# A change to a kernel

A Trainium2 kernel in Tile. Each change is traced through the code before it is run; then its result is given, and at the end why.

## The inputs

From the reference program:

~~~python
D_MODEL = 2048
BATCH = 1
SEQ = 256
DEPTH = 2
EPS = 1e-6
MLA_HEADS = 8
Q_LORA_RANK = 512
KV_LORA_RANK = 512
QK_NOPE_DIM = 128
QK_ROPE_DIM = 64
QK_HEAD_DIM = QK_NOPE_DIM + QK_ROPE_DIM
V_HEAD_DIM = 128
ROPE_THETA = 10000.0
Q_BLOCK = 128
MLA_KV_IN = KV_LORA_RANK + QK_ROPE_DIM
CONV_GROUPS = 8
CONV_GROUP_WIDTH = 64
CONV_CHANNELS = CONV_GROUPS * CONV_GROUP_WIDTH
CONV_WIDTH = 31
GDN_HEADS = 4
GDN_K_DIM = 128
GDN_V_DIM = 128
GDN_SHORT_CONV = 5
GDN_CHUNK = 64
GDN_QK_W = GDN_HEADS * GDN_K_DIM
GDN_V_W = GDN_HEADS * GDN_V_DIM
D_IN = Q_LORA_RANK + MLA_KV_IN + 2 * CONV_CHANNELS + 2 * GDN_QK_W + 2 * GDN_V_W + 4 * GDN_HEADS
D_MIX = MLA_HEADS * V_HEAD_DIM + CONV_CHANNELS + GDN_V_W
D_FF = -(-8 * D_MODEL // (3 * 256)) * 256
kernel_name = "hybrid_mla_conformer_gdn_encoder"
~~~

The reference program's inputs, by name, type and shape:

~~~text
x: float32 [1, 256, 2048]
positions: int32 [1, 256]
pre_mix_norm: float32 [2, 2048]
w_in: float32 [2, 2048, 4176]
q_a_norm: float32 [2, 512]
w_uq: float32 [2, 512, 1536]
kv_a_norm: float32 [2, 512]
w_ukv: float32 [2, 512, 2048]
conv_dw_w: float32 [2, 31, 1, 512]
conv_dw_b: float32 [2, 512]
conv_ln_g: float32 [2, 512]
conv_ln_b: float32 [2, 512]
gdn_conv_w: float32 [2, 5, 1, 1536]
gdn_a_log: float32 [2, 2, 4]
gdn_dt_bias: float32 [2, 2, 4]
gdn_out_norm: float32 [2, 128]
w_out: float32 [2, 2048, 2048]
post_mix_norm: float32 [2, 2048]
pre_ffn_norm: float32 [2, 2048]
w_gate: float32 [2, 2048, 5632]
w_up: float32 [2, 2048, 5632]
w_down: float32 [2, 5632, 2048]
post_ffn_norm: float32 [2, 2048]
~~~

## The kernel

This version passes the check below. Parts that the changes do not touch are left out, as marked.

~~~python
import math
from contextlib import ExitStack
import concourse.bass as bass
import concourse.tile as tile
from concourse import mybir
from concourse.masks import make_identity
from concourse._compat import with_exitstack
F32 = mybir.dt.float32
F32R = mybir.dt.float32r
I32 = mybir.dt.int32
AF = mybir.ActivationFunctionType
ALU = mybir.AluOpType
AX = mybir.AxisListType
P = 128
EPS = 1e-6
DM = 2048
SEQ = 256
NT = 2
DEPTH = 2
DFF = 5632
NH = 8
GH = 4
CONVW = 31
SHORT = 5
ATT_SCALE = 192 ** -0.5
MAGIC = 12582912.0
C_CQ, C_CKV, C_KR, C_A, C_G = 0, 512, 1024, 1088, 1600
C_GQ, C_GK, C_GV, C_GZ, C_AB = 2112, 2624, 3136, 3648, 4160
BUDGET = 1.2
ORDER = "g a gq gk misc gv cq ckv z 0 1 2 3"
SLEEP1 = 2
SLEEP2 = 3
SLEEP3 = 3
PAIRS = 0
_DBG = None
def _dbg(nc, name, ap):
    if _DBG is not None:
        _DBG(nc, name, ap)
@with_exitstack
def kernel_body(
    ctx: ExitStack,
    tc: tile.TileContext,
    x, positions, pre_mix_norm, w_in, q_a_norm, w_uq, kv_a_norm, w_ukv,
    conv_dw_w, conv_dw_b, conv_ln_g, conv_ln_b, gdn_conv_w, gdn_a_log, gdn_dt_bias,
    gdn_out_norm, w_out, post_mix_norm, pre_ffn_norm, w_gate, w_up, w_down,
    post_ffn_norm, inv_freq, out,
):
    nc = tc.nc
    act, dve, pe, pool, sync = nc.scalar, nc.vector, nc.tensor, nc.gpsimd, nc.sync
    const = ctx.enter_context(tc.tile_pool(name="const", bufs=1))
    upool = ctx.enter_context(tc.tile_pool(name="upool", bufs=66))
    wpool = ctx.enter_context(tc.tile_pool(name="wpool", bufs=3))
    small = ctx.enter_context(tc.tile_pool(name="small", bufs=2))
    dram = ctx.enter_context(tc.tile_pool(name="dram", bufs=2, space=bass.MemoryType.DRAM))
    psa = ctx.enter_context(tc.tile_pool(name="psa", bufs=4, space=bass.MemoryType.PSUM))
    psb = ctx.enter_context(tc.tile_pool(name="psb", bufs=4, space=bass.MemoryType.PSUM))
    def U(dt=F32):
        return upool.tile([P, 512], dt, tag="u", name="u")
    def TP():
        return psb.tile([P, 512], F32, tag="tp", name="tp")
    def SM(n, tag=None):
        return small.tile([P, n], F32, tag=tag or f"sm{n}", name="sm")
    def v3(ap, a):
        return ap.rearrange("p (a b) -> p a b", a=a)
    def bc(ap, axis, n):
        ap = ap.unsqueeze(axis)
        shp = list(ap.shape)
        shp[axis] = n
        return ap.broadcast_to(shp)
    xs = const.tile([P, NT, DM], F32, name="xs")
    for c in range(4):
        for t in range(NT):
            sync.dma_start(xs[:, t, c * 512:(c + 1) * 512],
                           x[t * P:(t + 1) * P, c * 512:(c + 1) * 512])
    ident = const.tile([P, P], F32, name="ident")
    make_identity(nc, ident)
    NV = 53
# ... lines 78 to 93 left out
    cols = const.tile([P, 4, P], F32, name="cols")
    vps = TP()
    for i, n in enumerate((NV * DEPTH, 4 * CONVW, 4 * CONVW, 60 * DEPTH)):
        pe.transpose(vps[:, i * P:i * P + n], vrows[0:n, i * P:(i + 1) * P], ident[0:n, 0:n])
        dve.tensor_copy(out=cols[:, i, 0:n], in_=vps[:, i * P:i * P + n])
    def vcol(l, i, c):
        o = voff[(l, i)] + c
        return cols[:, 0, o:o + 1]
    PRE_MIX, PRE_FFN, QA, KVA, LNG, LNB, DWB, ONORM = range(8)
    ones = const.tile([P, P], F32, name="ones")
    pool.memset(ones, 1.0)
    def masked(dst, src, pattern, base, cm):
        pool.affine_select(out=dst, in_=src, pattern=pattern, compare_op=ALU.is_ge, fill=0.0,
                           base=base, channel_multiplier=cm)
    incl = const.tile([P, 2, P], F32, name="incl")
    masked(incl[:, 0], ones, [[1, P]], 0, -1)
    masked(incl[:, 1], ones, [[-1, P]], 0, 1)
    sfx = const.tile([P, 2, P], F32, name="sfx")
    masked(sfx[:, 0], ones, [[-1, P]], -1, 1)
    masked(sfx[:, 1], ones, [[1, P]], -1, -1)
    half = v3(U()[:, 0:256], 2)
    masked(half[:, 0], ones, [[0, P]], 63, -1)
    masked(half[:, 1], ones, [[0, P]], -64, 1)
    cen = const.tile([P, 2, P], F32, name="cen")
    dve.tensor_tensor(out=cen, in0=incl, in1=half, op=ALU.subtract)
    lim = const.tile([P, 2, P], F32, name="lim")
    dve.tensor_scalar(out=lim, in0=incl, scalar1=1e30, scalar2=-1e5, op0=ALU.mult, op1=ALU.add)
    LV = [16, 32, 64]
    lvm = const.tile([P, len(LV), 2, P], F32, name="lvm")
# ... lines 123 to 132 left out
    bdm = const.tile([P, P], F32, name="bdm")
    masked(v3(bdm, 8), v3(ones, 8), [[-16, 8], [0, 16]], 0, 1)
    masked(v3(bdm, 8), v3(bdm, 8), [[16, 8], [0, 16]], 15, -1)
    posi = const.tile([P, NT], I32, name="posi")
    act.dma_start(posi, positions.rearrange("o (t p) -> p (o t)", p=P))
    invb = const.tile([P, 32], F32, name="invb")
    act.dma_start(invb, inv_freq.rearrange("(o n) -> o n", o=1).broadcast_to([P, 32]))
    posf = const.tile([P, NT], F32, name="posf")
# ... lines 141 to 159 left out
    tab = const.tile([P, 2, NT, 32], F32, name="tab")
# ... lines 161 to 176 left out
    alog = const.tile([P, DEPTH, 8], F32, name="alog")
    dtb = const.tile([P, DEPTH, 8], F32, name="dtb")
# ... lines 179 to 181 left out
    ealog = const.tile([P, DEPTH, 8], F32, name="ealog")
    act.activation(out=ealog, in_=alog, func=AF.Exp)
    one_c = ones[:, 0:1]
    def rsqrt(v, mul, eps, n, tag):
        w = SM(n, f"rsw{n}")
        y = SM(n, tag + "y")
        t = SM(n, f"rst{n}")
        dve.tensor_scalar(out=w, in0=v, scalar1=mul, scalar2=eps, op0=ALU.mult, op1=ALU.add)
        dve.tensor_scalar(out=y.bitcast(I32), in0=w.bitcast(I32), scalar1=1, scalar2=None,
                          op0=ALU.logical_shift_right)
        dve.tensor_scalar(out=y.bitcast(I32), in0=y.bitcast(I32), scalar1=-1,
                          scalar2=0x5F3759DF, op0=ALU.mult, op1=ALU.add)
        for _ in range(3):
            dve.tensor_tensor(out=t, in0=y, in1=y, op=ALU.mult)
            dve.scalar_tensor_tensor(out=t, in0=t, scalar=-0.5, in1=w, op0=ALU.mult, op1=ALU.mult)
            dve.scalar_tensor_tensor(out=y, in0=t, scalar=1.5, in1=y, op0=ALU.add, op1=ALU.mult)
        return y
    class Background:
        def __init__(self):
            self.tasks, self.sleep, self.chain = {}, {}, {}
            self.debt = 0.0
        def add(self, name, gen, chain=True, first=False):
            rest = dict(self.tasks) if first else {}
            if first:
                self.tasks.clear()
            self.tasks[name] = gen
            self.tasks.update(rest)
            self.sleep[name] = 0
            self.chain[name] = chain
        def _advance(self, name):
            try:
                c = next(self.tasks[name]) or 0.0
            except StopIteration:
                del self.tasks[name]
                return 0.0
            if c < 0:
                self.sleep[name] = int(-c)
                c = 0.0
            return c
        def step(self, budget):
            self.debt = max(self.debt - budget, -budget)
            for n in range(4):
                for name in list(self.tasks):
                    if self.debt >= 0:
                        return
                    if name not in self.tasks or (n and self.chain[name]):
                        continue
                    if self.sleep[name] > 0:
                        self.sleep[name] -= 1
                        continue
                    self.debt += self._advance(name)
        def ensure(self, *names):
            for name in names:
                while name in self.tasks:
                    self._advance(name)
    bg = Background()
    def hilo(hi, lo, src):
        act.copy(out=hi, in_=src)
        dve.tensor_tensor(out=lo, in0=src, in1=hi.bitcast(F32), op=ALU.subtract)
    def hilo_col(hi, lo, src, col):
        act.activation(out=hi, in_=src, func=AF.Identity, scale=col)
        dve.scalar_tensor_tensor(out=lo, in0=src, scalar=col, in1=hi.bitcast(F32),
                                 op0=ALU.mult, op1=ALU.subtract)
    def dense(lhs, ks, n, load, evac, ch=2, need=None, pre=None):
        acc = [psa.tile([P, 512], F32, tag="acc", name="acc") for _ in range(NT)]
        for u in range(0, len(ks), ch):
            kc = ks[u:u + ch]
            m = len(kc)
            ws = wpool.tile([P, 1024], F32, tag="ws", name="ws", bufs=4)
            wv = ws[:, 0:m * n].rearrange("p (c n) -> p c n", c=m)
            load(wv, kc[0], m)
            wh = wpool.tile([P, 1024], F32R, tag="wh", name="wh")
            wl = wpool.tile([P, 1024], F32R, tag="wl", name="wl")
            hilo(wh[:, 0:m * n], wl[:, 0:m * n], ws[:, 0:m * n])
            for c, k in enumerate(kc):
                i = u + c
                if need is not None:
                    bg.ensure(*need(k))
                rh = wh[:, c * n:(c + 1) * n]
                rl = wl[:, c * n:(c + 1) * n]
                for t in range(NT):
                    xh, xl = lhs(k, t)
                    o = acc[t][:, 0:n]
                    pe.matmul(o, xh, rh, start=(i == 0), stop=False)
                    pe.matmul(o, xl, rh, start=False, stop=False)
                    pe.matmul(o, xh, rl, start=False, stop=(i == len(ks) - 1))
            bg.step(BUDGET)
        if pre is not None:
            pre()
        for t in range(NT):
            evac(t, acc[t][:, 0:n])
    def wload(w, n0, n):
        def load(dst, k0, m):
            sync.dma_start(dst, w[k0 * P:(k0 + m) * P, n0:n0 + n].rearrange("(c p) n -> p c n", p=P))
        return load
    def norm_T(src, ncp, l, vi, c0=0):
        tiles = []
        for cp in range(ncp):
            ps = TP()
            for c in range(2):
                for t in range(NT):
                    pe.transpose(ps[:, c * 256 + t * P:c * 256 + (t + 1) * P],
                                 src(2 * cp + c, t), ident)
            hi, lo = U(F32R), U(F32R)
            for c in range(2):
                s = slice(c * 256, (c + 1) * 256)
                hilo_col(hi[:, s], lo[:, s], ps[:, s], vcol(l, vi, c0 + 2 * cp + c))
            tiles.append((hi, lo))
        return tiles
    def pair_lhs(tiles):
        def lhs(k, t):
            hi, lo = tiles[k // 2]
            o = (k % 2) * 256 + t * P
            return hi[:, o:o + P], lo[:, o:o + P]
        return lhs
    def row_rstd(l, name):
        ssq = SM(NT, "xssq")
        for t in range(NT):
            part = SM(4, "xpart")
            for c in range(4):
                junk = U()
                act.activation(out=junk, in_=xs[:, t, c * 512:(c + 1) * 512], func=AF.Square,
                               accum_out=part[:, c:c + 1])
            dve.tensor_reduce(out=ssq[:, t:t + 1], in_=part, axis=AX.X, op=ALU.add)
        return rsqrt(ssq, 1.0 / DM, EPS, NT, name)
    def residual(parts, ssqp, rname):
        for t in range(NT):
            ssq = SM(1, "rssq")
            dve.tensor_reduce(out=ssq, in_=ssqp[t], axis=AX.X, op=ALU.add)
            r = rsqrt(ssq, 1.0 / DM, EPS, 1, rname)
            for c in range(4):
                xv = xs[:, t, c * 512:(c + 1) * 512]
                dve.scalar_tensor_tensor(out=xv, in0=parts[(c, t)], scalar=r[:, 0:1], in1=xv,
                                         op0=ALU.mult, op1=ALU.add)
    wb = {}
    def post_weight(ap, l):
        w = [U() for _ in range(4)]
        for c in range(4):
            pool.dma_start(w[c], ap[l, c * 512:(c + 1) * 512].unsqueeze(0).broadcast_to([P, 512]))
        return w
    for l in range(DEPTH):
        hT = norm_T(lambda c, t: xs[:, t, c * P:(c + 1) * P], 8, l, PRE_MIX)
        hl = pair_lhs(hT)
        K16 = list(range(16))
        rxb = []
        kr0 = U()
        gab = SM(32, "gab")
        def load_misc(dst, k0, m):
            rows = w_in[l, k0 * P:(k0 + m) * P]
            sync.dma_start(dst[:, :, 0:64], rows[:, C_KR:C_KR + 64].rearrange("(c p) n -> p c n", p=P))
            sync.dma_start(dst[:, :, 64:80], rows[:, C_AB:C_AB + 16].rearrange("(c p) n -> p c n", p=P))
        def ev_misc(t, ps):
            act.activation(out=kr0[:, t * 64:(t + 1) * 64], in_=ps[:, 0:64], func=AF.Identity,
                           scale=rxb[0][:, t:t + 1])
            dve.tensor_scalar(out=gab[:, t * 16:(t + 1) * 16], in0=ps[:, 64:80],
                              scalar1=rxb[0][:, t:t + 1], scalar2=None, op0=ALU.mult)
        def rotate(dst, src, cs, sn):
            a = src.shape[1]
            u1, u2 = U()[:, 0:128], U()[:, 0:128]
            u1v = v3(u1, 4)[:, 0:2 * a].rearrange("p (a h) n -> p a h n", h=2)
            u2v = v3(u2, 4)[:, 0:2 * a].rearrange("p (a h) n -> p a h n", h=2)
            s4 = src.rearrange("p a (h n) -> p a h n", h=2)
            dve.tensor_tensor(out=u1v, in0=s4, in1=bc(cs, 2, 2), op=ALU.mult)
            dve.tensor_tensor(out=u2v, in0=s4, in1=bc(sn, 2, 2), op=ALU.mult)
            dve.tensor_tensor(out=dst[:, :, 0:32], in0=u1v[:, :, 0], in1=u2v[:, :, 1], op=ALU.subtract)
            dve.tensor_tensor(out=dst[:, :, 32:64], in0=u1v[:, :, 1], in1=u2v[:, :, 0], op=ALU.add)
        krT = U()
        def rope_k():
            krr = U()
            krr3 = krr[:, 0:256].rearrange("p (t r n) -> p t r n", t=NT, r=2)
            rotate(krr3[:, :, 0], v3(kr0[:, 0:128], 2), cosT, sinT)
            dve.tensor_copy(out=krr3[:, :, 1], in_=krr3[:, :, 0])
            yield 1.0
            ps = TP()
            for t in range(NT):
                pe.transpose(ps[:, t * P:(t + 1) * P], krr[:, t * P:(t + 1) * P], ident)
            act.copy(out=krT[:, 0:256], in_=ps[:, 0:256])
            yield 0.2
        G = {}
        def gates():
            gab5 = gab.rearrange("p (t d k h) -> p t d k h", t=NT, d=2, k=2)
            xa = SM(16, "xa")
            xa4 = xa.rearrange("p (t d h) -> p t d h", t=NT, d=2)
            dve.tensor_tensor(out=xa4, in0=gab5[:, :, :, 0],
                              in1=bc(dtb[:, l].rearrange("p (d h) -> p d h", d=2), 1, NT), op=ALU.add)
            nax = SM(16, "nax")
            dve.scalar_tensor_tensor(out=nax, in0=xa, scalar=-1.0, in1=xa, op0=ALU.mult, op1=ALU.min)
            act.activation(out=nax, in_=nax, func=AF.Exp)
            beta = SM(16, "beta")
            be4 = beta.rearrange("p (t d h) -> p t d h", t=NT, d=2)
            dve.tensor_scalar(out=be4, in0=gab5[:, :, :, 1], scalar1=-1.0, scalar2=80.0,
                              op0=ALU.mult, op1=ALU.min)
            act.activation(out=beta, in_=beta, func=AF.Exp)
            act.activation(out=nax, in_=nax, func=AF.Ln, bias=one_c)
            dve.scalar_tensor_tensor(out=xa, in0=xa, scalar=0.0, in1=nax, op0=ALU.max, op1=ALU.add)
            gg = SM(16, "gg")
            dve.scalar_tensor_tensor(out=v3(gg, NT), in0=v3(xa, NT), scalar=-1.0,
                                     in1=bc(ealog[:, l], 1, NT), op0=ALU.mult, op1=ALU.mult)
            gg4 = gg.rearrange("p (t d h) -> p t d h", t=NT, d=2)
            dve.tensor_scalar(out=beta, in0=beta, scalar1=1.0, scalar2=None, op0=ALU.add)
            dve.reciprocal(out=beta, in_=beta)
            yield 1.0
            gps = TP()
            gp5 = gps[:, 0:48].rearrange("p (d k t h) -> p d k t h", d=2, k=3, t=NT)
            for d in range(2):
                for k, m in enumerate((cen, incl, sfx)):
                    pe.matmul(gp5[:, d, k], m[:, d], gg4[:, :, d], start=True, stop=True)
            gcs = SM(48, "gcs")
            dve.tensor_copy(out=gcs, in_=gps[:, 0:48])
            egs = SM(32, "egs")
            act.activation(out=v3(egs, 2), in_=v3(gcs, 2)[:, :, 8:24], func=AF.Exp)
            G.update(gcs=gcs, gcs5=gcs.rearrange("p (d k t h) -> p d k t h", d=2, k=3, t=NT),
                     eg5=egs.rearrange("p (d k t h) -> p d k t h", d=2, k=2, t=NT), beta=beta, be4=be4)
            yield 0.5
        def short_conv(nat, base, outs):
            for cp in range(2):
                src = U()
                ps = TP()
                for c in range(2):
                    for t in range(NT):
                        hc = 2 * cp + c
                        pe.transpose(ps[:, c * 256 + t * P:c * 256 + (t + 1) * P],
                                     nat[t][:, hc * P:(hc + 1) * P], ident)
                act.copy(out=src, in_=ps)
                yield 0.3
                out = U()
                for n, j in enumerate((2, 0, 1, 3, 4)):
                    off = j - 2
                    lo, hi = max(0, -off), min(SEQ, SEQ - off)
                    for c in range(2):
                        ci = base + 2 * cp + c
                        wc = cols[:, 3, 60 * l + 12 * j + ci:60 * l + 12 * j + ci + 1]
                        o = out[:, c * 256 + lo:c * 256 + hi]
                        i = src[:, c * 256 + lo + off:c * 256 + hi + off]
                        if n == 0:
                            dve.tensor_scalar(out=o, in0=i, scalar1=wc, scalar2=None, op0=ALU.mult)
                        else:
                            dve.scalar_tensor_tensor(out=o, in0=i, scalar=wc, in1=o,
                                                     op0=ALU.mult, op1=ALU.add)
                    if n % 2:
                        yield 1.3
                act.activation(out=out, in_=out, func=AF.Silu)
                outs.append(out)
                yield 0.6
        qT, kT, vT = [], [], []
        def hsl(tl, h, t):
            return tl[h // 2][:, (h % 2) * 256 + t * P:(h % 2) * 256 + (t + 1) * P]
        MM = [(d, t) for d in range(2) for t in range(NT)]
        def gdn_prep():
            nps = TP()
            for i, tl in enumerate((qT, kT)):
                for cp in range(2):
                    sq = U()
                    act.activation(out=sq, in_=tl[cp], func=AF.Square)
                    for c in range(2):
                        for t in range(NT):
                            j = i * 8 + t * 4 + 2 * cp + c
                            pe.matmul(nps[:, 2 * j:2 * j + 2], sq[:, c * 256 + t * P:c * 256 + (t + 1) * P],
                                      ones[:, 0:2], start=True, stop=True)
                yield 0.3
            nss = SM(16, "nss")
            dve.tensor_copy(out=nss, in_=nps[:, 0:32].rearrange("p (n b) -> p n b", b=2)[:, :, 0])
            rn = rsqrt(nss, 1.0, EPS, 16, "rn")
            rk = rn[:, 8:16]
            b2, inr, rows = SM(16, "b2"), SM(8, "inr"), SM(16, "rows")
            b24 = b2.rearrange("p (t d h) -> p t d h", t=NT, d=2)
            rk2 = SM(8, "rk2")
            dve.tensor_tensor(out=rk2, in0=rk, in1=rk, op=ALU.mult)
            dve.tensor_tensor(out=b24, in0=G["be4"], in1=bc(v3(rk2, NT), 2, 2), op=ALU.mult)
            dve.scalar_tensor_tensor(out=inr, in0=nss[:, 8:16], scalar=EPS, in1=rk, op0=ALU.add, op1=ALU.mult)
            r4 = rows.rearrange("p (h d t) -> p h d t", h=GH, d=2)
            for d in range(2):
                dve.tensor_copy(out=r4[:, :, d], in_=G["gcs5"][:, d, 0].rearrange("p t h -> p h t"))
            nege = SM(8, "nege")
            for t in range(NT):
                dve.tensor_scalar(out=nege[:, t * 4:t * 4 + 4], in0=G["eg5"][:, 1 - t, 0, t], scalar1=-1.0,
                                  scalar2=None, op0=ALU.mult)
            yield 2.0
            ps = TP()
            pe.transpose(ps[0:16, 0:P], rows, ident)
            rT = U()
            dve.tensor_copy(out=rT[0:16, 0:P], in_=ps[0:16, 0:P])
            rd = dram.tile([16, P], F32, name="rd")
            pool.dma_start(rd, rT[0:16, 0:P])
            gBs = [U() for _ in range(GH)]
            for h in range(GH):
                pool.dma_start(v3(gBs[h], 4), rd[4 * h:4 * h + 4].unsqueeze(0).broadcast_to([P, 4, P]))
            G.update(rn=rn, b24=b24, nege=nege, gB=gBs)
            yield 0.3
            kd, vk = [U(), U()], [U(), U()]
            for t in range(NT):
                ps = TP()
                for h in range(GH):
                    pe.transpose(ps[:, h * P:(h + 1) * P], hsl(kT, h, t), ident)
                dve.tensor_tensor(out=v3(kd[t], 4), in0=v3(ps, 4), in1=bc(G["eg5"][:, t, 1, t], 2, P),
                                  op=ALU.mult)
                yield 0.7
                ps = TP()
                for h in range(GH):
                    pe.transpose(ps[:, h * P:(h + 1) * P], hsl(vT, h, t), ident)
                dve.tensor_tensor(out=v3(vk[t], 4), in0=v3(ps, 4), in1=bc(inr[:, t * 4:t * 4 + 4], 2, P),
                                  op=ALU.mult)
                yield 0.7
            G.update(kd=kd, vk=vk)
        Bs, Ps = {}, {}
        def gdn_mats():
            Cc = U()
            C5 = Cc[:, 0:256].rearrange("p (h d t c) -> p h d t c", h=GH, d=2, t=NT)
            for h in range(GH):
                gB = G["gB"][h]
                for i, (d, t) in enumerate(MM):
                    sl = slice(i * P, (i + 1) * P)
                    dve.scalar_tensor_tensor(out=gB[:, sl], in0=gB[:, sl], scalar=G["gcs5"][:, d, 0, t, h:h + 1],
                                             in1=lim[:, d], op0=ALU.subtract, op1=ALU.min)
                act.activation(out=gB, in_=gB, func=AF.Exp)
                kq = TP()
                for t in range(NT):
                    pe.matmul(kq[:, t * P:(t + 1) * P], hsl(kT, h, t), hsl(kT, h, t), start=True, stop=True)
                    pe.matmul(kq[:, (2 + t) * P:(3 + t) * P], hsl(kT, h, t), hsl(qT, h, t), start=True, stop=True)
                yield 0.8
                Pm, B = U(), U()
                for i, (d, t) in enumerate(MM):
                    sl = slice(i * P, (i + 1) * P)
                    dve.scalar_tensor_tensor(out=B[:, sl], in0=gB[:, sl], scalar=G["b24"][:, t, d, h:h + 1],
                                             in1=kq[:, t * P:(t + 1) * P], op0=ALU.mult, op1=ALU.mult)
                dve.tensor_tensor(out=v3(Pm, 2), in0=v3(gB, 2), in1=bc(kq[:, 256:512], 1, 2), op=ALU.mult)
                bd = U()
                pool.tensor_tensor(out=v3(bd, 4), in0=v3(B, 4), in1=bc(bdm, 1, 4), op=ALU.mult)
                Bs[h], Ps[h] = B, Pm
                yield 1.5
                ps = TP()
                for t in range(NT):
                    pe.transpose(ps[:, t * P:(t + 1) * P], bd[:, t * P:(t + 1) * P], ident)
                for d, src in enumerate((ps, bd)):
                    dve.tensor_reduce(out=C5[:, h, d],
                                      in_=src[:, d * 256:(d + 1) * 256].rearrange("p (t b c) -> p t c b", t=NT, b=8),
                                      axis=AX.X, op=ALU.add)
                yield 0.7
            cd = dram.tile([16, P, 16], F32, name="cd")
            pool.dma_start(cd.rearrange("m p c -> p m c"), Cc[:, 0:256].rearrange("p (m c) -> p m c", m=16))
            Mt = U()
            pool.dma_start(Mt[:, 0:256], cd.rearrange("m (b r) c -> (m b) (r c)", b=8))
            N = U()
            pool.memset(N[:, 0:256], 0.0)
            pool.memset(N[:, 0:256:17], 1.0)
            yield -SLEEP1
            M3 = v3(Mt[:, 0:256], 16)
            N3 = v3(N[:, 0:256], 16)
            tmp = U()
            for i in range(1, 16):
                tv = tmp[:, 0:i * i].rearrange("p (c j) -> p c j", c=i)
                dve.tensor_tensor(out=tv, in0=N3[:, 0:i, 0:i].rearrange("p j c -> p c j"),
                                  in1=bc(M3[:, i, 0:i], 1, i), op=ALU.mult)
                dve.tensor_reduce(out=N3[:, i, 0:i], in_=tv, axis=AX.X, op=ALU.add, negate=True)
                if i % 4 == 0:
                    yield 1.0
            dve.tensor_copy(out=v3(N[:, 256:512], 16), in_=N3.rearrange("p r c -> p c r"))
            nd = dram.tile([2, 16, P, 16], F32, name="nd")
            pool.dma_start(nd.rearrange("k m (b r) c -> (m b) k (r c)", b=8), v3(N, 2))
            Nc = U()
            for k in range(2):
                pool.dma_start(v3(Nc[:, k * 256:(k + 1) * 256], 16), nd[k].rearrange("m p c -> p m c"))
            G["Nc"] = Nc
            yield 0.6
            yield -SLEEP2
        osb = [U(), U()]
        def gdn_head(h):
# ... lines 549 to 551 left out
            R, L = U(), U()
# ... lines 553 to 557 left out
            for k, s in enumerate(LV):
                nb = P // (2 * s)
                def halves(tl, d, hf):
                    return tl[:, d * 256:(d + 1) * 256].rearrange("p (m f s) -> p m f s", f=2, s=s)[:, :, hf]
                def half(tl, i, hf):
                    return tl[:, i * P:(i + 1) * P].rearrange("p (n f s) -> p n f s", f=2, s=s)[:, :, hf]
                X = U()
                pool.memset(X, 0.0)
                def pv(ps, i):
                    return ps[:, i * 64:(i + 1) * 64].rearrange("p (n s) -> p n s", s=s)
                def pd(ps, d):
                    return ps[:, d * P:(d + 1) * P].rearrange("p (n s) -> p n s", s=s)
                def lm(d):
                    return lvm[:, k, 1 - d].rearrange("p (n f s) -> p n f s", f=2, s=s)[:, :, d]
                ps = TP()
                for i, (d, t) in enumerate(MM):
                    pe.matmul(pv(ps, i), B[:, i * P:(i + 1) * P], half(L, i, d), start=True, stop=True)
                for d in range(2):
                    dve.tensor_tensor(out=halves(X, d, d).rearrange("p (t n) s -> p t n s", t=NT),
                                      in0=pd(ps, d).rearrange("p (t n) s -> p t n s", t=NT),
                                      in1=bc(lm(d), 1, NT), op=ALU.mult)
                yield 0.4
                ps = TP()
                for i, (d, t) in enumerate(MM):
                    pe.matmul(pv(ps, i), X[:, i * P:(i + 1) * P], half(R, i, 1 - d), start=True, stop=True)
                if s < 64:
                    for i, (d, t) in enumerate(MM):
                        pe.matmul(pv(ps[:, 256:512], i), R[:, i * P:(i + 1) * P], half(X, i, d), start=True, stop=True)
                    for d in range(2):
                        dve.tensor_tensor(out=halves(L, d, d), in0=halves(L, d, d), in1=pd(ps[:, 256:512], d),
                                          op=ALU.subtract)
                for d in range(2):
                    dve.tensor_tensor(out=halves(R, d, 1 - d), in0=halves(R, d, 1 - d), in1=pd(ps, d), op=ALU.subtract)
                yield 0.8
            hs = slice(h * P, (h + 1) * P)
            vk, kd = G["vk"], G["kd"]
            vw, S = U(), U()
            ps = TP()
            for d in range(2):
                m = 2 * d + d
                pe.matmul(ps[:, d * P:(d + 1) * P], R[:, m * P:(m + 1) * P], vk[d][:, hs], start=True, stop=True)
            for d in range(2):
                dve.tensor_scalar(out=vw[:, d * P:(d + 1) * P], in0=ps[:, d * P:(d + 1) * P],
                                  scalar1=G["b24"][:, d, d, h:h + 1], scalar2=None, op0=ALU.mult)
            yield 0.4
            for d in range(2):
                pe.matmul(ps[:, (2 + d) * P:(3 + d) * P], kd[d][:, hs], vw[:, d * P:(d + 1) * P],
                          start=True, stop=True)
            act.copy(out=S[:, 0:256], in_=ps[:, 256:512])
            yield 0.0
            ps = TP()
            for d in range(2):
                t = 1 - d
                pe.matmul(ps[:, d * P:(d + 1) * P], hsl(kT, h, t), S[:, d * P:(d + 1) * P], start=True, stop=True)
                pe.matmul(ps[:, (2 + d) * P:(3 + d) * P], hsl(qT, h, t), S[:, d * P:(d + 1) * P], start=True, stop=True)
            qs = U()
            for d in range(2):
                t = 1 - d
                dve.scalar_tensor_tensor(out=S[:, (2 + d) * P:(3 + d) * P], in0=ps[:, d * P:(d + 1) * P],
                                         scalar=G["nege"][:, t * 4 + h:t * 4 + h + 1], in1=vk[t][:, hs],
                                         op0=ALU.mult, op1=ALU.add)
                act.activation(out=qs[:, t * P:(t + 1) * P], in_=ps[:, (2 + d) * P:(3 + d) * P],
                               func=AF.Identity, scale=G["eg5"][:, d, 0, t, h:h + 1])
            yield 0.4
            ps = TP()
            for d in range(2):
                m = 2 * d + 1 - d
                pe.matmul(ps[:, d * P:(d + 1) * P], R[:, m * P:(m + 1) * P], S[:, (2 + d) * P:(3 + d) * P],
                          start=True, stop=True)
            for d in range(2):
                dve.tensor_scalar(out=vw[:, (2 + d) * P:(3 + d) * P], in0=ps[:, d * P:(d + 1) * P],
                                  scalar1=G["b24"][:, 1 - d, d, h:h + 1], scalar2=None, op0=ALU.mult)
            yield 0.4
            ps = TP()
            for t in range(NT):
                for d in range(2):
                    m = 2 * d + t
                    vsl = vw[:, d * P:(d + 1) * P] if t == d else vw[:, (2 + d) * P:(3 + d) * P]
                    pe.matmul(ps[:, t * P:(t + 1) * P], Pm[:, m * P:(m + 1) * P], vsl,
                              start=(d == 0), stop=(d == 1))
            for t in range(NT):
                dve.tensor_tensor(out=osb[t][:, hs], in0=qs[:, t * P:(t + 1) * P], in1=ps[:, t * P:(t + 1) * P],
                                  op=ALU.add)
            yield 0.4
        ocT, gz = [], []
        def together(*gens):
            live = list(gens)
            while live:
                cost = rest = 0.0
                for g in list(live):
                    try:
                        c = next(g) or 0.0
                        rest = max(rest, -c)
                        cost += max(c, 0.0)
                    except StopIteration:
                        live.remove(g)
                yield -rest if rest > 0 else cost
        def gdn():
            yield from gates()
            bg.ensure("sq", "sk", "sv")
            yield from gdn_prep()
            yield from gdn_mats()
            if PAIRS:
                yield from together(gdn_head(0), gdn_head(1))
                yield from together(gdn_head(2), gdn_head(3))
            else:
                yield from together(*[gdn_head(h) for h in range(GH)])
            while not gz:
                yield -1
            rq = G["rn"][:, 0:8]
            ossq = SM(8, "ossq")
            for t in range(NT):
                sq = U()
                act.activation(out=sq, in_=osb[t], func=AF.Square)
                dve.tensor_reduce(out=ossq[:, t * 4:t * 4 + 4], in_=v3(sq, 4), axis=AX.X, op=ALU.add)
                yield 0.7
            rq2 = SM(8, "rq2")
            dve.tensor_tensor(out=rq2, in0=rq, in1=rq, op=ALU.mult)
            dve.tensor_tensor(out=ossq, in0=ossq, in1=rq2, op=ALU.mult)
            ro = rsqrt(ossq, 1.0 / (128.0 * 128.0), EPS, 8, "ro")
            dve.tensor_scalar(out=rq2, in0=rq, scalar1=128.0 ** -0.5, scalar2=None, op0=ALU.mult)
            dve.tensor_tensor(out=ro, in0=ro, in1=rq2, op=ALU.mult)
            yield 1.2
            for t in range(NT):
                dve.tensor_tensor(out=v3(osb[t], 4), in0=v3(osb[t], 4), in1=bc(ro[:, t * 4:t * 4 + 4], 2, P), op=ALU.mult)
                dve.tensor_tensor(out=osb[t], in0=osb[t], in1=gz[t], op=ALU.mult)
                yield 1.3
                ps = TP()
                for h in range(GH):
                    pe.transpose(ps[:, h * P:(h + 1) * P], osb[t][:, h * P:(h + 1) * P], ident)
                hi, lo = U(F32R), U(F32R)
                hilo_col(hi, lo, ps, vcol(l, ONORM, 0))
                ocT.append((hi, lo))
                yield 0.7
        obT = []
        def conformer():
            yacc = [U(), U()]
            srcs = []
            for cp in range(2):
                src = U()
                ps = TP()
                for c in range(2):
                    for t in range(NT):
                        hc = 2 * cp + c
                        pe.transpose(ps[:, c * 256 + t * P:c * 256 + (t + 1) * P],
                                     glu[t][:, hc * P:(hc + 1) * P], ident)
                act.copy(out=src, in_=ps)
                srcs.append(src)
                yield 0.0
            order = [15] + [j for j in range(CONVW) if j != 15]
# ... lines 708 to 755 left out
        def attend(hp, qn, kv):
# ... lines 757 to 763 left out
            for i in range(2):
                for t in range(NT):
                    sl = slice(i * 256 + t * P, i * 256 + (t + 1) * P)
                    pe.transpose(ps[:, sl], qn[t][:, i * 192:i * 192 + P], ident)
                    pe.transpose(ps2[:, sl], kv[t][:, i * 256:i * 256 + P], ident)
            act.copy(out=qa, in_=ps)
            act.copy(out=ka, in_=ps2)
            yield 1.6
            ps = TP()
            for t in range(NT):
                pe.transpose(ps[:, t * P:(t + 1) * P], qr[:, t * P:(t + 1) * P], ident)
            act.copy(out=qra[:, 0:256], in_=ps[:, 0:256])
            ohi, olo = U(F32R), U(F32R)
            oaT[hp] = (ohi, olo)
            yield 0.0
            def head(i):
                rs = slice(64 * i, 64 * i + 64)
                ps = TP()
                for t in range(NT):
                    o = ps[:, t * 256:(t + 1) * 256]
                    pe.matmul(o, qa[:, i * 256 + t * P:i * 256 + (t + 1) * P], ka[:, i * 256:(i + 1) * 256],
                              start=True, stop=False)
                    pe.matmul(o, qra[rs, t * P:(t + 1) * P], krT[rs, 0:256], start=False, stop=True)
                mx = SM(2, "mx")
                dve.tensor_reduce(out=mx, in_=v3(ps, 2), axis=AX.X, op=ALU.max)
                dve.tensor_scalar(out=mx, in0=mx, scalar1=-ATT_SCALE, scalar2=None, op0=ALU.mult)
                pr = U()
                sm = SM(2, "sume")
                for t in range(NT):
                    act.activation(out=pr[:, t * 256:(t + 1) * 256], in_=ps[:, t * 256:(t + 1) * 256],
                                   func=AF.Exp, scale=ATT_SCALE, bias=mx[:, t:t + 1],
                                   accum_out=sm[:, t:t + 1])
                yield 0.8
                dve.reciprocal(out=sm, in_=sm)
                for t in range(NT):
                    dve.tensor_scalar(out=pr[:, t * 256:(t + 1) * 256], in0=pr[:, t * 256:(t + 1) * 256],
                                      scalar1=sm[:, t:t + 1], scalar2=None, op0=ALU.mult)
                ps = TP()
                for kt in range(NT):
                    for t in range(NT):
                        pe.transpose(ps[:, kt * 256 + t * P:kt * 256 + (t + 1) * P],
                                     pr[:, t * 256 + kt * P:t * 256 + (kt + 1) * P], ident)
                pT = U()
                act.copy(out=pT, in_=ps)
                yield 0.5
                ps = TP()
                for kt in range(NT):
                    pe.matmul(ps[:, 0:256], kv[kt][:, i * 256 + P:(i + 1) * 256],
                              pT[:, kt * 256:(kt + 1) * 256], start=(kt == 0), stop=(kt == 1))
                hilo(ohi[:, i * 256:(i + 1) * 256], olo[:, i * 256:(i + 1) * 256], ps[:, 0:256])
                yield 0.4
            yield from together(head(0), head(1))
        def proj(n0, func=AF.Identity, pre=None):
            o = [U(), U()]
            def ev(t, ps):
                act.activation(out=o[t], in_=ps, func=func, scale=rxb[0][:, t:t + 1])
            dense(hl, K16, 512, wload(w_in[l], n0, 512), ev, pre=pre)
            return o
        def latent(n0, nm):
            o = [U(), U()]
            ssq = SM(NT, nm + "s")
            def ev(t, ps):
                act.activation(out=o[t], in_=ps, func=AF.Identity, scale=rxb[0][:, t:t + 1])
                junk = U()
                act.activation(out=junk, in_=o[t], func=AF.Square, accum_out=ssq[:, t:t + 1])
            dense(hl, K16, 512, wload(w_in[l], n0, 512), ev)
            return o, ssq
        def latent_T(o, ssq, vi, nm, dst):
            dst["r"] = rsqrt(ssq, 1.0 / 512, EPS, NT, nm)
            dst["T"] = []
            yield 1.0
            for cp in range(2):
                dst["T"] += norm_T(lambda c, t: o[t][:, (2 * cp + c) * P:(2 * cp + c + 1) * P], 1, l, vi, 2 * cp)
                yield 0.8
        lq, lkv, cv = {}, {}, {}
        glu = [U(), U()]
        def ev_a(t, ps):
            dve.scalar_tensor_tensor(out=glu[t], in0=ps, scalar=rxb[0][:, t:t + 1], in1=cv["gate"][t],
                                     op0=ALU.mult, op1=ALU.mult)
        def pair(hp):
            qn = [U(), U()]
            kv = [U(), U()]
            def ev_q(t, ps):
                act.activation(out=qn[t][:, 0:384], in_=ps, func=AF.Identity, scale=lq["r"][:, t:t + 1])
            def ev_kv(t, ps):
                act.activation(out=kv[t], in_=ps, func=AF.Identity, scale=lkv["r"][:, t:t + 1])
            bg.ensure("lq")
            dense(pair_lhs(lq["T"]), list(range(4)), 384, wload(w_uq[l], 384 * hp, 384), ev_q)
            bg.ensure("lkv")
            dense(pair_lhs(lkv["T"]), list(range(4)), 512, wload(w_ukv[l], 512 * hp, 512), ev_kv)
            bg.ensure("rope_k")
            bg.add(f"att{hp}", attend(hp, qn, kv))
        for n, step in enumerate(ORDER.split()):
            pre = (lambda: rxb.append(row_rstd(l, "rx"))) if n == 0 else None
            if step in ("gq", "gk", "gv"):
                i = ("gq", "gk", "gv").index(step)
                nat = proj((C_GQ, C_GK, C_GV)[i], pre=pre)
                bg.add("s" + step[1], short_conv(nat, 4 * i, (qT, kT, vT)[i]), first=True)
                if step == "gv":
                    bg.add("gdn", gdn(), first=True)
            elif step == "misc":
                dense(hl, K16, 80, load_misc, ev_misc, ch=8)
                bg.add("rope_k", rope_k())
            elif step == "g":
                cv["gate"] = proj(C_G, AF.Sigmoid, pre=pre)
            elif step == "a":
                dense(hl, K16, 512, wload(w_in[l], C_A, 512), ev_a)
                bg.add("conf", conformer(), chain=False)
            elif step == "cq":
                bg.add("lq", latent_T(*latent(C_CQ, "lq"), QA, "lq", lq), first=True)
            elif step == "ckv":
                bg.add("lkv", latent_T(*latent(C_CKV, "lk"), KVA, "lk", lkv), first=True)
            elif step == "z":
                gz += proj(C_GZ, AF.Silu)
            else:
                pair(int(step))
        def tok_lhs(tl):
            def lhs(c, t):
                hi, lo = tl[t]
                return hi[:, c * P:(c + 1) * P], lo[:, c * P:(c + 1) * P]
            return lhs
        wpm = post_weight(post_mix_norm, l)
        la, lb, lc = pair_lhs(oaT), pair_lhs(obT), tok_lhs(ocT)
        def need_mix(k):
            return [f"att{k // 2}"] if k < 8 else ["conf"] if k < 12 else ["gdn"]
        def lmix(k, t):
            return la(k, t) if k < 8 else lb(k - 8, t) if k < 12 else lc(k - 12, t)
        def out_proj(lhs, passes, w, wpm, need=None):
            parts = {}
            ssqp = [SM(4, "ssqp0"), SM(4, "ssqp1")]
            for i, ks in enumerate(passes):
                last = i == len(passes) - 1
                for nb in range(4):
                    if i == 0:
                        parts[(nb, 0)], parts[(nb, 1)] = U(), U()
                    def ev(t, ps):
                        o = parts[(nb, t)]
                        if not last:
                            act.copy(out=o, in_=ps)
                            return
                        if i > 0:
                            dve.tensor_tensor(out=o, in0=o, in1=ps, op=ALU.add)
                            ps = o
                        junk = U()
                        act.activation(out=junk, in_=ps, func=AF.Square, accum_out=ssqp[t][:, nb:nb + 1])
                        dve.tensor_tensor(out=o, in0=ps, in1=wpm[nb], op=ALU.mult)
                    dense(lhs, ks, 512, wload(w, nb * 512, 512), ev, need=need)
            return parts, ssqp
        passes = [list(range(8)), [12, 13, 14, 15, 8, 9, 10, 11]]
# ... lines 913 to 920 left out
        for fb in range(11):
            sg = [U(), U()]
            hn = [U(), U()]
            def ev_g(t, ps):
                act.activation(out=sg[t], in_=ps, func=AF.Silu, scale=rfb[0][:, t:t + 1])
            def ev_u(t, ps):
                dve.scalar_tensor_tensor(out=hn[t], in0=ps, scalar=rfb[0][:, t:t + 1], in1=sg[t],
                                         op0=ALU.mult, op1=ALU.mult)
                pt = TP()
                for c in range(4):
                    pe.transpose(pt[:, c * P:(c + 1) * P], hn[t][:, c * P:(c + 1) * P], ident)
                hi, lo = U(F32R), U(F32R)
                hilo(hi, lo, pt)
                hid[(fb, t)] = (hi, lo)
            dense(h2l, K16, 512, wload(w_gate[l], fb * 512, 512), ev_g,
                  pre=None if fb else lambda: rfb.append(row_rstd(l, "rf")))
            dense(h2l, K16, 512, wload(w_up[l], fb * 512, 512), ev_u)
        def hlhs(k, t):
            hi, lo = hid[(k // 4, t)]
            return hi[:, (k % 4) * P:(k % 4 + 1) * P], lo[:, (k % 4) * P:(k % 4 + 1) * P]
# ... lines 941 to 946 left out
_INS = ["x", "positions", "pre_mix_norm", "w_in", "q_a_norm", "w_uq", "kv_a_norm", "w_ukv",
# ... lines 948 to 950 left out
def kernel(**inputs):
# ... lines 952 to 963 left out
    for name, a in arrs:
        arrays[f"in_{name}_dram"] = a
        args.append(nc.dram_tensor(f"in_{name}_dram", a.shape, _mybir.dt.from_np(a.dtype), kind="ExternalInput").ap())
    args.append(nc.dram_tensor("out_0_dram", (SEQ, DM), _mybir.dt.float32, kind="ExternalOutput").ap())
# ... lines 968 to 972 left out
~~~

## The check

Each version is built for the chip and then run in the instruction-level simulator with its race detector on. The run must end, and the outputs must be finite and agree with the reference within bounds. A version can fail by a data race, a semaphore race, a deadlock, NaN or inf, wrong values, a read of memory that it has not written, or a refusal by the build. The simulator fills memory that was never written with NaN and refuses most reads of bytes that still belong to an earlier tile. Tile gives a tile its slot at its first write; tiles of one tag take their slots in the order in which the code first writes them, while other ready work may be reordered; a deadlock over slots is found when the kernel is built. The race detector takes semaphore waits and drains, with what follows from them, as order. Queue order serves between TensorE's matmuls and transposes, except in the row-tile case below; on another engine it does not order a compute instruction's write after an earlier compute instruction's read, whatever the distance. It also counts as data races, when nothing orders them, two engines on one PSUM bank and 32-partition quadrant, reads included; two matmuls from different row tiles of one tiling mode into one bank and quadrant; and two Pool instructions in which different Q7 cores both read or both write the same 16 partitions, the cores being counted from each operand's start partition. A wait on an engine's compute instruction covers its earlier compute instructions. Most reads of SBUF or PSUM bytes last written under another tensor's name are refused, padding included.

## Change 1, to the kernel above

~~~diff
--- before.py
+++ after.py
@@ -27,11 +27,12 @@
 C_CQ, C_CKV, C_KR, C_A, C_G = 0, 512, 1024, 1088, 1600
 C_GQ, C_GK, C_GV, C_GZ, C_AB = 2112, 2624, 3136, 3648, 4160
 BUDGET = 1.2
-ORDER = "g a gq gk misc gv cq ckv z 0 1 2 3"
+ORDER = "gq gk ckv gv cq g a 0 1 2 3 z"
 SLEEP1 = 2
 SLEEP2 = 3
 SLEEP3 = 3
 PAIRS = 0
+KVCH = 3
 _DBG = None
 def _dbg(nc, name, ap):
     if _DBG is not None:
@@ -326,15 +327,6 @@
         rxb = []
         kr0 = U()
         gab = SM(32, "gab")
-        def load_misc(dst, k0, m):
-            rows = w_in[l, k0 * P:(k0 + m) * P]
-            sync.dma_start(dst[:, :, 0:64], rows[:, C_KR:C_KR + 64].rearrange("(c p) n -> p c n", p=P))
-            sync.dma_start(dst[:, :, 64:80], rows[:, C_AB:C_AB + 16].rearrange("(c p) n -> p c n", p=P))
-        def ev_misc(t, ps):
-            act.activation(out=kr0[:, t * 64:(t + 1) * 64], in_=ps[:, 0:64], func=AF.Identity,
-                           scale=rxb[0][:, t:t + 1])
-            dve.tensor_scalar(out=gab[:, t * 16:(t + 1) * 16], in0=ps[:, 64:80],
-                              scalar1=rxb[0][:, t:t + 1], scalar2=None, op0=ALU.mult)
         def rotate(dst, src, cs, sn):
             a = src.shape[1]
             u1, u2 = U()[:, 0:128], U()[:, 0:128]
@@ -653,8 +645,9 @@
                         live.remove(g)
                 yield -rest if rest > 0 else cost
         def gdn():
-            yield from gates()
             bg.ensure("sq", "sk", "sv")
+            while not G:
+                yield -1
             yield from gdn_prep()
             yield from gdn_mats()
             if PAIRS:
@@ -828,6 +821,36 @@
                 act.activation(out=junk, in_=o[t], func=AF.Square, accum_out=ssq[:, t:t + 1])
             dense(hl, K16, 512, wload(w_in[l], n0, 512), ev)
             return o, ssq
+        def latent_kv():
+            o = [U(), U()]
+            half = SM(2 * NT, "lkh")
+            ssq = SM(NT, "lks")
+            n = 296
+            r = 512 - n
+            def load_b(dst, k0, m):
+                rows = w_in[l, k0 * P:(k0 + m) * P]
+                sync.dma_start(dst[:, :, 0:r + 64],
+                               rows[:, C_CKV + n:C_KR + 64].rearrange("(c p) n -> p c n", p=P))
+                sync.dma_start(dst[:, :, r + 64:n], rows[:, C_AB:C_AB + 16].rearrange("(c p) n -> p c n", p=P))
+            def square(t, i, sl):
+                junk = U()
+                act.activation(out=junk[:, sl], in_=o[t][:, sl], func=AF.Square,
+                               accum_out=half[:, 2 * t + i:2 * t + i + 1])
+            def ev_a(t, ps):
+                act.activation(out=o[t][:, 0:n], in_=ps, func=AF.Identity, scale=rxb[0][:, t:t + 1])
+                square(t, 0, slice(0, n))
+                dve.tensor_tensor(out=ssq[:, t:t + 1], in0=half[:, 2 * t:2 * t + 1],
+                                  in1=half[:, 2 * t + 1:2 * t + 2], op=ALU.add)
+            def ev_b(t, ps):
+                dve.tensor_scalar(out=gab[:, t * 16:(t + 1) * 16], in0=ps[:, r + 64:n],
+                                  scalar1=rxb[0][:, t:t + 1], scalar2=None, op0=ALU.mult)
+                act.activation(out=o[t][:, n:512], in_=ps[:, 0:r], func=AF.Identity, scale=rxb[0][:, t:t + 1])
+                act.activation(out=kr0[:, t * 64:(t + 1) * 64], in_=ps[:, r:r + 64], func=AF.Identity,
+                               scale=rxb[0][:, t:t + 1])
+                square(t, 1, slice(n, 512))
+            dense(hl, K16, n, load_b, ev_b, ch=KVCH)
+            dense(hl, K16, n, wload(w_in[l], C_CKV, n), ev_a, ch=KVCH)
+            return o, ssq
         def latent_T(o, ssq, vi, nm, dst):
             dst["r"] = rsqrt(ssq, 1.0 / 512, EPS, NT, nm)
             dst["T"] = []
@@ -861,9 +884,6 @@
                 bg.add("s" + step[1], short_conv(nat, 4 * i, (qT, kT, vT)[i]), first=True)
                 if step == "gv":
                     bg.add("gdn", gdn(), first=True)
-            elif step == "misc":
-                dense(hl, K16, 80, load_misc, ev_misc, ch=8)
-                bg.add("rope_k", rope_k())
             elif step == "g":
                 cv["gate"] = proj(C_G, AF.Sigmoid, pre=pre)
             elif step == "a":
@@ -872,7 +892,10 @@
             elif step == "cq":
                 bg.add("lq", latent_T(*latent(C_CQ, "lq"), QA, "lq", lq), first=True)
             elif step == "ckv":
-                bg.add("lkv", latent_T(*latent(C_CKV, "lk"), KVA, "lk", lkv), first=True)
+                o, ssq = latent_kv()
+                bg.add("rope_k", rope_k(), first=True)
+                bg.add("lkv", latent_T(o, ssq, KVA, "lk", lkv), first=True)
+                bg.add("gates", gates(), first=True)
             elif step == "z":
                 gz += proj(C_GZ, AF.Silu)
             else:
~~~

### Trace

1. Hunks in order.
- Constants: `ORDER` becomes `gq gk ckv gv cq g a 0 1 2 3 z`; `KVCH = 3` is new.
- `load_misc` and `ev_misc` are removed; `kr0` and `gab` lose their writers there.
- `gdn()` drops `yield from gates()` and polls `G`.
- `latent_kv` is new: tags `lkh` and `lks`, two dense calls of width 296, tags `ws`/`wh`/`wl`/`acc`, and some `u` tiles.
- The `misc` branch goes.
- The `ckv` branch adds `rope_k`, `lkv` and `gates` as tasks.

2. Do the shapes of `latent_kv` fit? n = 296, r = 216. `rows[:, C_CKV + n:C_KR + 64]` is columns 808 to 1088, 280 wide, and `dst[:, :, 0:r + 64]` is 280. The second load fills 280:296 with 16 columns. With ch=3, 3·296 = 888 of 1024. Trips: u = 0, 3, ..., 15; the last has m = 1. `stop=(i == len(ks) - 1)` fires at i = 15. The output is 296 fp32, 1184 bytes, inside one 2 KiB bank. No fault in shape.

3. Are all bytes written before they are read? `ev_b` runs first and writes o[t][:, 216 columns from 296], `kr0`, `gab` and `half` column 2t+1. `ev_a` writes o[t][:, 0:296] and column 2t, then adds both into `ssq`. `latent_T` reads all 512 columns afterwards. `rxb[0]` is appended by `pre` on `gq`, which is n == 0. `ones`-style operands are unchanged. Closed by `o[t][:, n:512]` and `o[t][:, 0:n]` together covering the tile.

4. Does `while not G: yield -1` spin for ever under an `ensure`? After `ckv` the tasks are [gates, lkv, rope_k]. On gv's step 1 gates advances (1.0) and lkv (1.0); on step 2 gates advances again and runs `G.update(gcs=...)`. `gdn` is added only after gv. `G` is not empty by then. The `while not gz` loop is first forced by `need_mix` in `out_proj`, after `z`. No spin.

5. Other data orders. `cv["gate"]` comes from g before a. The `lq`, `lkv` and `rope_k` tasks are ensured in `pair`. All are met.

6. What does z moving last do to the lifetime of `u` tiles? `hT = norm_T(..., 8, ...)` is 8 pairs (hi, lo), so 16 `u` tiles, read by `dense(hl, ...)` up to z. Formerly z stood before the four pairs, so these 16 were dead there. Now they are live through the pairs and z. The pool is `bufs=66`, unchanged. First writes follow code order, so more than 66 tiles live at one point in that order means a first write waits on a reader that comes later.

7. How far is gdn when the pairs run? Count of `bg.step`, one per chunk, a chain task at most once per step.
- cq, 8 steps: gdn's first advance drains sv by `ensure`, and the prep yields 0.3, 0.3, 2.0, 0.3, four of 0.7 fill steps 1 to 8.
- g, 8 steps: lq takes its share; mats runs through heads 0 and 1 (0.8, 1.5, 0.7 each), with step 4 lost to debt 0.1.
- a, 8 steps: heads 2 and 3 by step 6, `-SLEEP1` at step 7, sleep 2 to 1 at step 8.
- Pairs, 2+2 steps each, 16 in all: step 1 sleeps (conf advances up to 4 times); steps 2 to 4 carry the three 1.0 yields; step 5 carries 0.6; step 6 carries `-SLEEP2`; then three sleeping steps in which conf and att0 get budget.
So `gdn_head` starts at about steps 11 to 13, late in pair 2 or in pair 3. Costs inside conf and attend shift this by a step or two, as those lines are partly left out.

8. What happens from there? Four heads run `together`: per level 4·0.4 = 1.6, then 4·0.8 = 3.2, against 1.2 per step. gdn stands before conf and the att tasks, so they starve: debt after 3.2 leaves whole steps idle. Three levels cost 14.4, that is 12 steps, so the levels last from pair 3 well into z's 8 steps.

9. Count of `u` tiles live in the level phase during z's steps, from printed lines:
- hT: 16 at z's start (z still reads it)
- qT, kT: 4, read by `hsl` in the head tail
- krT: 1, read by attend
- kd, vk: 4
- Bs 4, Ps 4; R 4, L 4, X 4: 20
- qn and kv of four pairs, 2 + 2 each, waiting in att tasks: 16
- conf's yacc 2 and srcs 2: 4
That is 65 with no attend advanced. An attend that has advanced swaps two qn tiles for qa, ka and qra, +1, and its heads add pr and pT. The sleeping steps of step 7 let att0 advance at least once under plausible conf costs, giving about 67.

10. Check at pair 3 itself: during the kv dense the lkv tiles (`lkv["T"]`, 4) are also live, while pair 3's kv (2) is not yet written. Then 65 + 4 − 2 = 67 if X has been written by then, with no attend advanced. This also passes 66.

11. Is the count overstated? glu is taken as dead after its transposes; gB, Mt, N and Nc as dead; lq tiles as dead after pair 3's q dense; scratch as zero. kT and qT are certain, since the head tail reads both. conf cannot have finished: it was added after `a`, has 31 taps, and got only a handful of steps. In the former order the same moment lacked the 16 hT tiles, about 50, which fits 66.

12. After the levels: B, L and X (12) go, vw, S, qs (12) and osb (2) come, while att tasks still starve.

13. Who would free a slot? An X or vw first write on an earlier point of the code waits for a release by attend's reads or z's later matmuls. attend is traced after it, and z's last matmuls are too. For attend, whose own `u` tiles are first written later, that is likely a cycle, found when the kernel is built.

14. Weighing. The new dense split, the gates task and the `G` poll are sound. The remaining fault is the number of live `u` tiles, an estimated 67 or more against 66 slots; the margin is thin because conf and attend are partly hidden, though their hidden scratch adds tiles and does not remove any. The forecast is a slot deadlock at build; if the starvation of attend is less than estimated, the version would pass.

Verdict before the run: it deadlocks (chance of passing: 30 in 100).

### Result

The version deadlocked.

~~~text
DeadlockException: Deadlock detected!
Tile tp_3152 (needed by I-3154, InstMatmult from kernel.py::760) is waiting for a slot of tag 'tp' (without tag= or offset=, a tile's tag is its name) of pool 'psb' (bufs=4); all of that tag's slots are held by tp_3104, tp_3111, tp_3118, tp_3125.
Tile wh_3446 (needed by I-3448, InstTensorCopy from kernel.py::240) is waiting for a slot of tag 'wh' (without tag= or offset=, a tile's tag is its name) of pool 'wpool' (bufs=3); all of that tag's slots are held by wh_3132, wh_3400, wh_3424.
Tile acc_3420 (needed by I-3428, InstMatmult from kernel.py::266) is waiting for a slot of tag 'acc' (without tag= or offset=, a tile's tag is its name) of pool 'psa' (bufs=4); all of that tag's slots are held by acc_2860, acc_2861, acc_3254, acc_3255.
Tile ws_3555 (needed by I-3556, InstDMACopy from kernel.py::276) is waiting for a slot of tag 'ws' (without tag= or offset=, a tile's tag is its name) of pool 'wpool' (bufs=4); all of that tag's slots are held by ws_3444, ws_3468, ws_3491, ws_3535.
If the tiles on a line above must be live at the same time, raise bufs= for their tag or give some of them another tag.
  line 991, in kernel: with _tile.TileContext(nc) as tc:
~~~

## Trying a fix

The trace blamed `u`; the message names none. Line 760 is attend's first `pe.transpose(ps[:, sl], qn[t]...`, needing a fifth `tp`. The holders 3104, 3111, 3118, 3125 stand seven apart, as in the `gdn_head` tail: `vw`, `S`, `ps`, two matmuls, two `tensor_scalar`. All four heads suspend at `yield 0.4` still holding `ps`, since the `kd` matmuls and `act.copy` use it afterwards. Next come `wh_3132` and attend, before that chunk's matmuls: `bg.ensure(*need(k))` in `out_proj` runs an att task ahead of the heads' releases. The `wh`, `acc` and `ws` waits queue behind it. The new `ORDER`, with z last, brought these together. A repair must leave no `tp` held there; a fresh `TP()` after the yield does so and keeps the order.

~~~diff
--- before.py
+++ after.py
@@ -593,4 +593,5 @@
                                   scalar1=G["b24"][:, d, d, h:h + 1], scalar2=None, op0=ALU.mult)
             yield 0.4
+            ps = TP()
             for d in range(2):
                 pe.matmul(ps[:, (2 + d) * P:(3 + d) * P], kd[d][:, hs], vw[:, d * P:(d + 1) * P],
~~~

Each first `ps` now ends with its `tensor_scalar` reads before the yield, and the second is written and copied within one advance, so attend finds its two slots. Columns 256 to 512 are still written before the copy. `nps` and `kq` also cross yields, but hold one slot apiece in a sequential task. Left-out lines of conformer and the thin `u` margin in `out_proj` remain as risks; the failed build listed no `u` wait, which favours a pass. Chance of passing: 77 in 100.

The patched version passed the check.

The run confirms that ending the first `ps` before `yield 0.4` removes the slot deadlock; the patched version was not run on a chip. The fault is cured for the check, with `ORDER`, `KVCH` and `latent_kv` kept. The cost is one more `tp` tile per head. The run does not show that an att task driven by `bg.ensure` set it off. `nps` and `kq` still cross yields with one slot each; a fresh tile after the yield would not serve there, since columns written before it are read after it. The try's "must leave no `tp` held there" is too strict: attend's first advance uses two tiles, `ps` and `ps2`, so two of the four slots left free would serve it. The lines of attend that make `ps`, `ps2` and `qa` are left out, so their tags are read off the message and their uses.

## Why change 1 failed

The deciding rule is the check's: tiles of one tag are first written in code order, while other ready work may be reordered. Reordering could let the heads' kd·vw matmuls pass the blocked transpose, but not their releasing copy. `act.copy(out=S[:, 0:256], in_=ps[:, 256:512])` is the first write of `S`, a `u` tile, so it likely waits behind attend's `qa`, which is filled from the blocked tile. In the earlier kernel only the schedule protected these lines (likely).

On a chip. The build stops while the instructions are being ordered, so no program exists and nothing reaches a chip.

The trace in hindsight. A deadlock was reached by the wrong cause. Step 14 decided it: "The remaining fault is the number of live `u` tiles". The message lists no `u` tile; its first wait is for `tp`. Step 13 put the cycle at "An X or vw first write on an earlier point of the code waits for a release", whereas the blocked tile belongs to `attend`, after the `vw` stage. No step counted `psb` or looked at `ps` across `yield 0.4`. Steps 7 and 9 leaned on costs in left-out lines, and the 67 of step 10 rests on the timing of step 7. The 65 of step 9 adds up as listed, but the totals above 66 in steps 9 and 10 are not borne out: the patched version keeps the same `ORDER` and `bufs=66` and passes. The findings on the dense split and `G` hold (steps 2 to 4).

To carry over. When a change reorders background generators, list each tile used on both sides of a `yield`, multiply by the generators run together, and compare with the tag's `bufs` wherever another task taking that tag can be advanced in between, by `ensure` or by `step`. Slots that are all held there make a deadlock only if their release cannot run before the blocked tile is written, as when the releasing copy is itself a first write that comes, in code order, after one that waits for that tile.
